# A change to a kernel

A Trainium2 kernel in Tile for eight cores. Each change is traced through the code before it is run; then its result is given, and at the end why.

## The inputs

From the reference program:

~~~python
D_MODEL = 4096
BATCH = 1
SEQ = 256
DEPTH = 1
D_MIX = D_MODEL
MLSTM_WIDTH = D_MIX // 2
MLSTM_HEADS = 4
MLSTM_V_DIM = MLSTM_WIDTH // MLSTM_HEADS
MLSTM_QK_DIM = MLSTM_V_DIM // 2
MLSTM_QK_WIDTH = MLSTM_HEADS * MLSTM_QK_DIM
MLSTM_CHUNK = 64
CONV_WIDTH = 4
NSA_WIDTH = D_MIX - MLSTM_WIDTH
NSA_HEAD_DIM = 128
NSA_HEADS = NSA_WIDTH // NSA_HEAD_DIM
NSA_KV_GROUPS = 4
NSA_HPG = NSA_HEADS // NSA_KV_GROUPS
NSA_KV_WIDTH = NSA_KV_GROUPS * NSA_HEAD_DIM
CMP_BLOCK = 32
CMP_STRIDE = 16
SLC_BLOCK = 64
SLC_TOP_N = 16
WINDOW = 512
QUERY_BLOCK = 64
FORCE_BONUS = 1000.0
REL_BUCKETS = 32
REL_MAX_EXACT = REL_BUCKETS // 2
REL_MAX_DISTANCE = 1024
RMS_EPS = 1e-6
NEG_LOGIT = -1e30
SPLIT_SIZES = (
    MLSTM_QK_WIDTH, MLSTM_QK_WIDTH, MLSTM_WIDTH, MLSTM_WIDTH, MLSTM_WIDTH,
    MLSTM_HEADS, MLSTM_HEADS,
    NSA_WIDTH,
    NSA_KV_WIDTH, NSA_KV_WIDTH,
    NSA_KV_WIDTH, NSA_KV_WIDTH,
    NSA_KV_WIDTH, NSA_KV_WIDTH,
    3 * NSA_HEADS,
    NSA_WIDTH,
)
def setup_float32(seed: int = 0) -> dict:
    key = jax.random.key(0)
    ks = jax.random.split(key, 16)
    nrm = jax.random.normal
    f32 = jnp.float32
    return {
        "x": nrm(ks[0], (BATCH, SEQ, D_MODEL), f32),
        "norm_gain": 1.0 + 0.02 * nrm(ks[1], (D_MODEL,), f32),
        "w_in": nrm(ks[2], (D_MODEL, IN_COLS), f32) * D_MODEL ** -0.5,
        "w_conv": nrm(ks[3], (CONV_WIDTH, 2 * MLSTM_QK_WIDTH), f32) * CONV_WIDTH ** -0.5,
        "b_igate": 0.1 * nrm(ks[4], (MLSTM_HEADS,), f32),
        "b_fgate": 3.0 + 0.5 * nrm(ks[5], (MLSTM_HEADS,), f32),
        "mlstm_norm_gain": 1.0 + 0.02 * nrm(ks[6], (MLSTM_WIDTH,), f32),
        "cmp_k_pos": 0.1 * nrm(ks[7], (CMP_BLOCK, NSA_HEAD_DIM), f32),
        "cmp_k_w1": nrm(ks[8], (CMP_BLOCK, NSA_HEAD_DIM, NSA_HEAD_DIM), f32) * (CMP_BLOCK * NSA_HEAD_DIM) ** -0.5,
        "cmp_k_w2": nrm(ks[9], (NSA_HEAD_DIM, NSA_HEAD_DIM), f32) * NSA_HEAD_DIM ** -0.5,
        "cmp_v_pos": 0.1 * nrm(ks[10], (CMP_BLOCK, NSA_HEAD_DIM), f32),
        "cmp_v_w1": nrm(ks[11], (CMP_BLOCK, NSA_HEAD_DIM, NSA_HEAD_DIM), f32) * (CMP_BLOCK * NSA_HEAD_DIM) ** -0.5,
        "cmp_v_w2": nrm(ks[12], (NSA_HEAD_DIM, NSA_HEAD_DIM), f32) * NSA_HEAD_DIM ** -0.5,
        "rel_bias": 0.5 * nrm(ks[13], (REL_BUCKETS, NSA_HEADS), f32),
        "w_out": nrm(ks[14], (D_MIX, D_MODEL), f32) * D_MIX ** -0.5,
        "final_norm_gain": 1.0 + 0.02 * nrm(ks[15], (D_MODEL,), f32),
    }
def setup_float32(seed=0):
    import zlib
    import numpy as np
    out = dict(_drawn_inputs(seed))
    spreads = {}
    factors = {'norm_gain': 3.787,
     'b_igate': 8.0,
     'mlstm_norm_gain': 7.184,
     'cmp_k_pos': 8.0,
     'cmp_k_w1': 2.716,
     'cmp_k_w2': 2.771,
     'cmp_v_pos': 5.289,
     'final_norm_gain': 2.826}
    for name, (base, spread) in spreads.items():
        noise = np.random.default_rng([zlib.crc32(name.encode()), seed]).standard_normal(out[name].shape)
        drawn = base * np.exp(spread * noise) if base else spread * noise
        out[name] = jnp.asarray(drawn.astype(out[name].dtype))
    for name, factor in factors.items():
        out[name] = (out[name] * factor).astype(out[name].dtype)
    return out
def setup_inputs():
    return {k: jnp.asarray(v).astype(jnp.bfloat16) for k, v in setup_float32(0).items()}
~~~

## The kernel

This version passes the check below. Parts that the changes do not touch are left out, as marked.

~~~python
import numpy as np
from concourse import bass, mybir
BF = mybir.dt.bfloat16
F32 = mybir.dt.float32
ACTF = mybir.ActivationFunctionType
ALU = mybir.AluOpType
AX = mybir.AxisListType
KT = 32
PADS = 10
KG = 4
EPS = 1e-6
NEG = -1e30
C_MQ, C_MK, C_MV, C_MO, C_MZ, C_MG = 0, 1024, 2048, 4096, 6144, 8192
C_AQ, C_CK, C_CV, C_SK, C_SV, C_WK, C_WV = 8200, 10248, 10760, 11272, 11784, 12296, 12808
C_AG, C_AZ = 13320, 13368
BUCKET_START = list(range(17)) + [21, 27, 35, 46, 59, 77, 99, 128, 166, 216]
def input_shard_spec():
    return {"w_out": (None, ("core_a", "core_b", "hbm"))}
def _bucket(d):
    b = 0
    for i, s in enumerate(BUCKET_START):
        if d >= s:
            b = i
    return b
def _bf16_consts():
    c = np.zeros((128, 256), np.float32)
    c[:, 0:128] = np.eye(128)
    c[:, 128:256] = np.eye(128)[::-1]
    return c
def _f32_consts():
    c = np.zeros((128, 768), np.float32)
    s = np.arange(128)[:, None]
    t = np.arange(256)[None, :]
    c[:, 0:256] = s <= t
    c[:, 256:512] = (s + 128) <= t
    c[:, 512:640] = np.eye(128)
    c[:, 640:768] = np.where(s > t[:, :128], 1e30, 0.0)
    return c
def _onehot():
    oh = np.zeros((32, 1024), np.float32)
    mk = np.zeros((4, 1024), np.float32)
    for u in range(512):
        for base, d in ((0, u - 255), (512, 255 - u)):
            if d < 0:
                mk[:, base + u] = NEG
            else:
                oh[_bucket(min(d, 255)), base + u] = 1.0
    return oh, mk
def _bf16(a):
    import ml_dtypes
    return np.ascontiguousarray(a).astype(ml_dtypes.bfloat16)
def kernel(tc, ins, outs):
# ... lines 53 to 74 left out
    dp = tc.tile_pool(name="dp", bufs=1, space=bass.MemoryType.DRAM)
    def ps_acc(name):
        return acc.tile([128, 512], F32, name=name, tag="acc")
    def ps_wk(name, dt=F32):
        n = 512 if dt == F32 else 1024
        return wk.tile([128, n], dt, name=name, tag="wk")
    with cp as cpool, sp as spool, accp as acc, zpp as zpl, wkp as wk, dp as dpool:
        def wtile(pool, name, bufs=4):
            return pool.tile([128, 8, 512], BF, name=name, tag="w", bufs=bufs)
        def wload(eng, dst, col, n, kg, a=0, b=8):
            r = kg * 1024
            return eng.dma_start(
                out=dst[:, a:b, :],
                in_=w_in[r + a * 128:r + b * 128, bass.ds(col, n)].rearrange("(j p) n -> p j n", p=128),
            )
        STEPS = ((0, 0, 4), (0, 4, 8), (1, 0, 4), (1, 4, 8), (2, 0, 8), (3, 0, 8))
        cb = cpool.tile([128, 256], BF, name="cb")
        ident = cb[:, 0:128]
        jrev = cb[:, 128:256]
        grow = cpool.tile([32, 128], BF, name="grow")
        nc.scalar.dma_start(out=grow[:], in_=ins["norm_gain"][:].rearrange("(j p) -> j p", p=128))
        nc.scalar.dma_start(out=cb[:], in_=cb_d[:, :])
        onesf = cpool.tile([128, 128], F32, name="onesf")
        nc.vector.memset(onesf[:], 1.0)
        mhalf = cpool.tile([128, 2], F32, name="mhalf")
        nc.vector.memset(mhalf[:], -0.5)
        gainT = cpool.tile([128, 32], F32, name="gainT")
        def gain_cols():
            gps = ps_wk("gps", BF)
            nc.tensor.transpose(gps[:, 0:32], grow[:], ident[0:32, 0:32])
            nc.vector.tensor_copy(out=gainT[:], in_=gps[:, 0:32])
        xr = cpool.tile([128, 2, 4096], BF, name="xr", tag="big16")
        xg = cpool.tile([128, KT, 256], BF, name="xg")
        ssq = cpool.tile([128, 2, KG], F32, name="ssq")
        def xload(kg):
            nc.sync.dma_start(
                out=xr[:, :, kg * 1024:(kg + 1) * 1024],
                in_=x[0, :, kg * 1024:(kg + 1) * 1024].rearrange("(i p) n -> p i n", p=128))
        def xpiece(kg):
            for half in range(2):
                tp = ps_wk("xtp", BF)
                for jj in range(4):
                    k = kg * 8 + half * 4 + jj
                    for i in range(2):
                        nc.tensor.transpose(tp[:, jj * 256 + i * 128:jj * 256 + (i + 1) * 128], xr[:, i, k * 128:(k + 1) * 128], ident)
                for jj in range(4):
                    k = kg * 8 + half * 4 + jj
                    src = tp[:, jj * 256:(jj + 1) * 256]
                    if jj % 2 == 0:
                        nc.vector.tensor_scalar(out=xg[:, k, :], in0=src, scalar1=gainT[:, k:k + 1], scalar2=None, op0=ALU.mult)
                    else:
                        nc.scalar.activation(out=xg[:, k, :], in_=src, func=ACTF.Copy, scale=gainT[:, k:k + 1])
        def xsq(kg):
            for i in range(2):
                sq = spool.tile([128, 1024], BF, name="sq", tag="sq", bufs=1)
                nc.scalar.activation(out=sq[:], in_=xr[:, i, kg * 1024:(kg + 1) * 1024], func=ACTF.Square, accum_out=ssq[:, i, kg:kg + 1])
        xload(0)
        pk = cpool.tile([128, 8, 512], BF, name="pk")
        nc.vector.memset(pk[:, 0, :], 0.0)
        nc.gpsimd.memset(pk[:, 1:8, :], 0.0)
        warm = pk[:, 0, :]
        with tc.manual_schedule(engines={mybir.EngineType.PE}):
            wps = ps_wk("warmps")
            for _ in range(9):
# ... lines 139 to 141 left out
        Y0 = cpool.tile([128, 4, 256], F32, name="Y0")
        wz = [cpool.tile([128, 8, 512], BF, name=f"wz{i}") for i in range(KG)]
        RB = cpool.tile([128, 256], F32, name="RB")
        rcol = cpool.tile([128, 2], F32, name="rcol")
        identf = cpool.tile([128, 128], F32, name="identf")
        nc.gpsimd.dma_start(out=identf[:], in_=cf_d[:, 512:640])
        def bcast_rows(col, name):
            dg = spool.tile([128, 2, 128], F32, name="dg" + name, tag="dg")
            for i in range(2):
                nc.vector.tensor_scalar(out=dg[:, i, :], in0=identf[:], scalar1=col[:, i:i + 1], scalar2=None, op0=ALU.mult)
            ps = ps_wk("bc" + name)
            nc.tensor.matmul(ps[:, 0:256], lhsT=onesf[:], rhs=dg[:].rearrange("p a b -> p (a b)"), start=True, stop=True)
            return ps
        def emit_rstd():
            mv = spool.tile([128, 2], F32, name="mv", bufs=1)
            nc.vector.tensor_reduce(out=mv[:], in_=ssq[:], axis=AX.X, op=ALU.add)
            nc.vector.tensor_scalar(out=mv[:], in0=mv[:], scalar1=1.0 / 4096, scalar2=EPS, op0=ALU.mult, op1=ALU.add)
            nc.scalar.activation(out=mv[:], in_=mv[:], func=ACTF.Sqrt)
            nc.vector.reciprocal(out=rcol[:], in_=mv[:])
            bps = bcast_rows(rcol, "r")
            nc.vector.tensor_copy(out=RB[:], in_=bps[:, 0:256])
        def cm_mms(ps, wt, kg, cols, first, last, j0=0, j1=8):
            for j in range(j0, j1):
                for ci, c in enumerate(cols):
                    p = ps[ci // 2]
                    m = nc.tensor.matmul(
                        p[:, (ci % 2) * 256:(ci % 2) * 256 + 256],
                        lhsT=wt[:, j, c:c + 128],
                        rhs=xg[:, kg * 8 + j, :],
                        start=(first and j == 0 and ci % 2 == 0),
                        stop=(last and j == 7 and (ci % 2 == 1 or ci == len(cols) - 1)),
                    )
                    if j == j0 and ci == 0:
                        m0 = m
            return m0
        def z_tile(q, name):
            ps = ps_acc(name)
            for kg in range(KG):
                cm_mms([ps], wz[kg], kg, [q * 128], kg == 0, kg == KG - 1)
            return ps
        z2ps = zpl.tile([128, 512], F32, name="z2ps")
        def z2_part(kg):
            cm_mms([z2ps], wz[kg], kg, [256], kg == 0, kg == KG - 1)
        yT = cpool.tile([128, 4, 256], BF, name="yT")
        wo4 = [cpool.tile([128, 8, 512], BF, name=f"wout{q}") for q in range(4)]
        w1 = [wo4[2 + i][:].rearrange("p a b -> p (a b)").rearrange("p (l e) -> p l e", e=128) for i in range(2)]
        xs = cpool.tile([128, 2, 512], BF, name="xs")
        fg = cpool.tile([128, 512], BF, name="fg")
        def load_wout(q):
            nc.sync.dma_start(out=wo4[q][:], in_=ins["w_out"][:, :].rearrange("(b q p) n -> p q b n", q=4, p=128)[:, q, :, :])
        def load_xs():
            nc.sync.dma_start(out=xs[:], in_=x[0, :, bass.ds(pid * 512, 512)].rearrange("(i p) n -> p i n", p=128))
            nc.sync.dma_start(out=fg[:], in_=ins["final_norm_gain"][bass.ds(pid * 512, 512)].partition_broadcast(128))
        G = cpool.tile([128, 4, 256], F32, name="G")
        rcv = cpool.tile([128, 8, 512], BF, name="rcv")
        def z_pre(q, ps):
            zs = spool.tile([128, 256], F32, name="zs", tag="zs")
            nc.vector.tensor_tensor(out=zs[:], in0=ps[:, 0:256], in1=RB[:], op=ALU.mult)
            th = spool.tile([128, 256], F32, name="zth", tag="zth")
            nc.scalar.activation(out=th[:], in_=zs[:], func=ACTF.Tanh, scale=0.5)
            nc.vector.scalar_tensor_tensor(out=G[:, q, :], in0=th[:], scalar=1.0, in1=zs[:], op0=ALU.add, op1=ALU.mult)
        def z_fin(q):
            nc.vector.tensor_tensor(out=yT[:, q, :], in0=G[:, q, :], in1=Y0[:, q, :], op=ALU.mult)
        wcol = cpool.tile([128, 20], F32, name="wcol")
        QT = cpool.tile([128, 4, 256], BF, name="QT")
        gg = cpool.tile([128, 2, 12], F32, name="gg")
        Bt = cpool.tile([128, 4, 256], BF, name="Bt")
        Bc = cpool.tile([15, 4, 256], BF, name="Bc")
        tm = cpool.tile([128, 2], F32, name="tm")
        w2 = cpool.tile([128, 2, 128], BF, name="w2")
        posT = cpool.tile([128, 2, 32], F32, name="posT")
        def mlstm_arm(ap):
            with tc.manual_schedule(engines={mybir.EngineType.PE, mybir.EngineType.Activation, mybir.EngineType.DVE}):
                gain_cols()
                xpiece(0)
            wg = ap.tile([128, KT, 8], BF, name="wg", bufs=1)
            nc.gpsimd.dma_start(out=wg[:], in_=w_in[:, C_MG:C_MG + 8].rearrange("(j p) n -> p j n", p=128))
            cf = ap.tile([128, 768], F32, name="cf", bufs=1)
            nc.gpsimd.dma_start(out=cf[:], in_=cf_d[:, :])
            U = [cf[:, 0:256], cf[:, 256:512]]
            pen = cf[:, 640:768]
            rows = ap.tile([20, 128], BF, name="rows", bufs=1)
            nc.gpsimd.dma_start(out=rows[0:8, :], in_=ins["w_conv"][:, bass.ds(h * 256, 256)].rearrange("w (a p) -> w a p", p=128))
            nc.gpsimd.dma_start(out=rows[8:16, :], in_=ins["w_conv"][:, bass.ds(h * 256 + 1024, 256)].rearrange("w (a p) -> w a p", p=128))
            nc.gpsimd.dma_start(out=rows[16:20, :], in_=ins["mlstm_norm_gain"][bass.ds(h * 512, 512)].rearrange("(a p) -> a p", p=128))
            bif = ap.tile([128, 2], BF, name="bif", bufs=1)
            nc.gpsimd.dma_start(out=bif[:, 0:1], in_=ins["b_igate"][bass.ds(h, 1)].partition_broadcast(128))
            nc.gpsimd.dma_start(out=bif[:, 1:2], in_=ins["b_fgate"][bass.ds(h, 1)].partition_broadcast(128))
            wqk = [wtile(ap, f"wqk{i}") for i in range(KG)]
            wv = [wtile(ap, f"wv{i}") for i in range(KG)]
            wo = [wtile(ap, f"wo{i}") for i in range(KG)]
            for kg, a, b in STEPS:
                wload(nc.sync, wqk[kg][:, :, 0:256], h * 256 + C_MQ, 256, kg, a, b)
                wload(nc.sync, wqk[kg][:, :, 256:512], h * 256 + C_MK, 256, kg, a, b)
                if kg < 3 and (a == 4 or kg == 2):
                    xload(kg + 1)
# ... lines 238 to 242 left out
                wload(nc.sync, wz[kg][:], h * 512 + C_MZ, 512, kg)
            load_xs()
            for q in range(4):
                load_wout(q)
            qk = [ps_acc("qk0"), ps_acc("qk1")]
            vps = [ps_acc("v0"), ps_acc("v1")]
            for kg in range(KG):
                cm_mms(qk, wqk[kg], kg, [0, 128, 256, 384], kg == 0, kg == KG - 1, 0, 4)
                if kg < 3:
                    xpiece(kg + 1)
                xsq(kg)
                cm_mms(qk, wqk[kg], kg, [0, 128, 256, 384], kg == 0, kg == KG - 1, 4, 8)
            gp = ps_wk("gp")
            for kg in range(KG):
                if kg == 1:
                    emit_rstd()
                for j in range(8):
                    k = kg * 8 + j
                    for i in range(2):
                        lt = xg[:, k, i * 128:(i + 1) * 128]
                        nc.tensor.matmul(vps[i][:], lhsT=lt, rhs=wv[kg][:, j, :], start=(k == 0), stop=(k == KT - 1))
                        nc.tensor.matmul(gp[:, i * 8:i * 8 + 8], lhsT=lt, rhs=wg[:, k, :], start=(k == 0 and i == 0), stop=(k == KT - 1 and i == 1))
            rps = ps_wk("rps", BF)
            nc.tensor.transpose(rps[:, 0:20], rows[:], ident[0:20, 0:20])
            nc.vector.tensor_copy(out=wcol[:], in_=rps[:, 0:20])
            gs = ap.tile([128, 2, 8], F32, name="gs", bufs=1)
            for i in range(2):
                nc.vector.tensor_scalar(out=gs[:, i, :], in0=gp[:, i * 8:i * 8 + 8], scalar1=rcol[:, i:i + 1], scalar2=None, op0=ALU.mult)
            ic = ap.tile([128, 2], F32, name="ic", bufs=1)
            fc = ap.tile([128, 2], F32, name="fc", bufs=1)
            nc.vector.tensor_tensor(out=ic[:].unsqueeze(2), in0=gs[:, :, bass.ds(h, 1)], in1=bif[:, 0:1].unsqueeze(1).to_broadcast([128, 2, 1]), op=ALU.add)
            nc.vector.tensor_tensor(out=fc[:].unsqueeze(2), in0=gs[:, :, bass.ds(h + 4, 1)], in1=bif[:, 1:2].unsqueeze(1).to_broadcast([128, 2, 1]), op=ALU.add)
            fa = ap.tile([128, 2], F32, name="fa", bufs=1)
            nc.scalar.activation(out=fa[:], in_=fc[:], func=ACTF.Abs)
            nc.scalar.activation(out=fa[:], in_=fa[:], func=ACTF.Exp, scale=-1.0)
            nc.scalar.activation(out=fa[:], in_=fa[:], func=ACTF.Ln, bias=1.0)
            nlf = ap.tile([128, 2], F32, name="nlf", bufs=1)
            nc.vector.scalar_tensor_tensor(out=nlf[:], in0=fc[:], scalar=0.0, in1=fa[:], op0=ALU.min, op1=ALU.subtract)
            nc.vector.tensor_scalar(out=nlf[:], in0=nlf[:], scalar1=-1.0, scalar2=None, op0=ALU.mult)
            ib = ap.tile([128, 2, 128], F32, name="ib", bufs=1)
            nb = ap.tile([128, 2, 128], F32, name="nb", bufs=1)
            for i in range(2):
                nc.vector.tensor_scalar(out=ib[:, i, :], in0=onesf[:], scalar1=ic[:, i:i + 1], scalar2=None, op0=ALU.mult)
                nc.vector.tensor_scalar(out=nb[:, i, :], in0=onesf[:], scalar1=nlf[:, i:i + 1], scalar2=None, op0=ALU.mult)
            aps = ps_wk("aps")
            nc.tensor.matmul(aps[:, 0:256], lhsT=nb[:, 0, :], rhs=U[0], start=True, stop=False)
            nc.tensor.matmul(aps[:, 0:256], lhsT=nb[:, 1, :], rhs=U[1], start=False, stop=False)
            nc.tensor.matmul(aps[:, 256:512], lhsT=nb[:, 0, :], rhs=U[0], start=False, stop=False)
            nc.tensor.matmul(aps[:, 256:512], lhsT=nb[:, 1, :], rhs=U[1], start=False, stop=False)
            nc.tensor.matmul(aps[:, 0:128], lhsT=ib[:, 0, :], rhs=identf[:], start=False, stop=False)
            nc.tensor.matmul(aps[:, 128:256], lhsT=ib[:, 1, :], rhs=identf[:], start=False, stop=True)
            acps = ps_wk("acps")
            nc.tensor.matmul(acps[:, 0:1], lhsT=U[0][:, 0:128], rhs=nlf[:, 0:1], start=True, stop=False)
# ... lines 296 to 299 left out
            acol = ap.tile([128, 2], F32, name="acol", bufs=1)
            nc.vector.tensor_copy(out=acol[:], in_=acps[:, 0:2])
            abc = ap.tile([128, 512], F32, name="abc", bufs=1)
            nc.vector.tensor_copy(out=abc[:], in_=aps[:])
            M = ap.tile([128, 256], F32, name="M", bufs=1)
            nc.vector.tensor_tensor_scan(out=M[:], data0=abc[:, 0:256], data1=abc[:, 0:256], initial=0.0, op0=ALU.max, op1=ALU.max)
            em = ap.tile([128, 256], F32, name="em", bufs=1)
            nc.vector.tensor_tensor(out=em[:], in0=abc[:, 256:512], in1=M[:], op=ALU.subtract)
            nc.scalar.activation(out=em[:], in_=em[:], func=ACTF.Exp)
            dt = ap.tile([128, 384], F32, name="dt", bufs=1)
            nc.vector.tensor_tensor(out=dt[:, 0:128], in0=M[:, 0:128], in1=pen, op=ALU.add)
            nc.vector.tensor_copy(out=dt[:, 128:256], in_=M[:, 128:256])
            nc.vector.tensor_tensor(out=dt[:, 256:384], in0=M[:, 128:256], in1=pen, op=ALU.add)
            nc.scalar.activation(out=dt[:, 0:256], in_=dt[:, 0:256], func=ACTF.Exp, scale=-1.0, bias=acol[:, 0:1])
            nc.scalar.activation(out=dt[:, 256:384], in_=dt[:, 256:384], func=ACTF.Exp, scale=-1.0, bias=acol[:, 1:2])
            qkT = ap.tile([128, 4, 256], BF, name="qkT", bufs=1)
            for ct in range(4):
                ci = ap.tile([128, 260], F32, name="ci", tag="ci")
                nc.vector.memset(ci[:, 0:4], 0.0)
                nc.vector.tensor_tensor(out=ci[:, 4:260], in0=qk[ct // 2][:, (ct % 2) * 256:(ct % 2) * 256 + 256], in1=RB[:], op=ALU.mult)
                cv = ap.tile([128, 256], F32, name="cv", tag="cv")
                def wc(w):
                    r = (0 if ct < 2 else 8) + w * 2 + ct % 2
                    return wcol[:, r:r + 1]
                nc.vector.tensor_scalar(out=cv[:], in0=ci[:, 4:260], scalar1=wc(3), scalar2=None, op0=ALU.mult)
                for w in range(3):
                    nc.vector.scalar_tensor_tensor(out=cv[:], in0=ci[:, w + 1:w + 257], scalar=wc(w), in1=cv[:], op0=ALU.mult, op1=ALU.add)
                th = ap.tile([128, 256], F32, name="cth", tag="cth")
                nc.scalar.activation(out=th[:], in_=cv[:], func=ACTF.Tanh, scale=0.5)
                nc.vector.scalar_tensor_tensor(out=qkT[:, ct, :], in0=th[:], scalar=1.0, in1=cv[:], op0=ALU.add, op1=ALU.mult)
            V = ap.tile([128, 2, 512], BF, name="V", bufs=1)
            for i in range(2):
                nc.scalar.activation(out=V[:, i, :], in_=vps[i][:], func=ACTF.Copy, scale=rcol[:, i:i + 1])
            sT = ps_wk("sT")
            for d in range(2):
# ... lines 335 to 337 left out
            pT = ap.tile([128, 384], BF, name="pT", bufs=1)
            nc.vector.scalar_tensor_tensor(out=pT[:], in0=sT[:, 0:384], scalar=1.0 / 64, in1=dt[:], op0=ALU.mult, op1=ALU.mult)
            onesb = ap.tile([128, 128], BF, name="onesb", bufs=1)
# ... lines 341 to 344 left out
            den = ap.tile([128, 256], F32, name="den", bufs=1)
            nc.scalar.activation(out=den[:], in_=qn[:, 0:256], func=ACTF.Abs)
            nc.vector.tensor_tensor(out=den[:], in0=den[:], in1=em[:], op=ALU.max)
            nc.vector.scalar_tensor_tensor(out=den[:], in0=den[:], scalar=4.0 * EPS, in1=den[:], op0=ALU.mult, op1=ALU.mult)
            num = Y0
            for q in range(4):
                nps = ps_wk("nps")
                nc.tensor.matmul(nps[:, 0:256], lhsT=V[:, 0, q * 128:(q + 1) * 128], rhs=pT[:, 0:256], start=True, stop=False)
                nc.tensor.matmul(nps[:, 128:256], lhsT=V[:, 1, q * 128:(q + 1) * 128], rhs=pT[:, 256:384], start=False, stop=True)
                nc.scalar.activation(out=num[:, q, :], in_=nps[:, 0:256], func=ACTF.Copy)
            op_ = [ps_acc("o0"), ps_acc("o1")]
            for kg in range(KG):
                cm_mms(op_, wo[kg], kg, [0, 128, 256, 384], kg == 0, kg == KG - 1)
            u2 = num
            sqb = ap.tile([128, 4, 256], BF, name="sqb", bufs=1)
            rr = ps_wk("rr")
            for q in range(4):
                os_ = ap.tile([128, 256], F32, name="os", tag="zs")
                nc.vector.tensor_tensor(out=os_[:], in0=op_[q // 2][:, (q % 2) * 256:(q % 2) * 256 + 256], in1=RB[:], op=ALU.mult)
                th = ap.tile([128, 256], F32, name="oth", tag="zth")
                nc.scalar.activation(out=th[:], in_=os_[:], func=ACTF.Tanh, scale=0.5)
                nc.vector.scalar_tensor_tensor(out=u2[:, q, :], in0=th[:], scalar=1.0, in1=num[:, q, :], op0=ALU.add, op1=ALU.mult)
                nc.scalar.activation(out=sqb[:, q, :], in_=u2[:, q, :], func=ACTF.Square)
                nc.tensor.matmul(rr[:, 0:256], lhsT=onesb[:], rhs=sqb[:, q, :], start=(q == 0), stop=(q == 3))
            vr = ap.tile([128, 256], F32, name="vr", bufs=1)
            nc.vector.scalar_tensor_tensor(out=vr[:], in0=rr[:, 0:256], scalar=1.0 / 512, in1=den[:], op0=ALU.mult, op1=ALU.add)
            RR = M
            nc.scalar.activation(out=RR[:], in_=vr[:], func=ACTF.Sqrt, scale=4.0)
            nc.vector.reciprocal(out=RR[:], in_=RR[:])
            for q in range(4):
                nc.vector.scalar_tensor_tensor(out=Y0[:, q, :], in0=Y0[:, q, :], scalar=wcol[:, 16 + q:17 + q], in1=RR[:], op0=ALU.mult, op1=ALU.mult)
            with tc.manual_schedule(engines={mybir.EngineType.PE}):
                mz = [z_tile(0, "mz")]
                mz1 = ps_acc("mz")
                mz.append(mz1)
                for kg in range(KG):
                    cm_mms([mz1], wz[kg], kg, [128], kg == 0, kg == KG - 1)
                    if kg == 1:
                        tc.mark_branch_hint_location("skip_n2", role, [mybir.EngineType.PE])
                for kg in range(3):
                    z2_part(kg)
            for q in range(2):
                z_pre(q, mz[q])
                z_fin(q)
        def nsa_arm(ap):
            with tc.manual_schedule(engines={mybir.EngineType.PE, mybir.EngineType.Activation, mybir.EngineType.DVE}):
                gain_cols()
                xpiece(0)
            oh = ap.tile([32, 1024], BF, name="oh", bufs=1)
            nc.scalar.dma_start(out=oh[:], in_=oh_d[:, :])
            bm = ap.tile([4, 1024], BF, name="bm", bufs=1)
            nc.scalar.dma_start(out=bm[:], in_=mk_d[:, :])
            rbias = ap.tile([32, 4], BF, name="rbias", bufs=1)
            nc.scalar.dma_start(out=rbias[:], in_=ins["rel_bias"][:, bass.ds(h * 4, 4)])
            nc.gpsimd.dma_start(out=tm[:], in_=tm_d[:, :])
            pos = ap.tile([32, 2, 128], BF, name="pos", bufs=1)
            for i, nme in enumerate(("k", "v")):
                nc.gpsimd.dma_start(out=w2[:, i, :], in_=ins[f"cmp_{nme}_w2"][:, :])
                nc.gpsimd.dma_start(out=pos[:, i, :], in_=ins[f"cmp_{nme}_pos"][:, :])
            wg = ap.tile([128, KT, 12], BF, name="wg", bufs=1)
            nc.gpsimd.dma_start(out=wg[:], in_=w_in[:, bass.ds(h * 12 + C_AG, 12)].rearrange("(j p) n -> p j n", p=128))
            wa = [wtile(ap, f"wa{i}", 5) for i in range(KG)]
            wbp = [ap.tile([128, 2, 8, 256], BF, name=f"wb{i}", tag="w", bufs=5) for i in range(2)]
            wb = [wbp[kg // 2][:, kg % 2, :, :] for kg in range(KG)]
            wq = [wtile(ap, f"wq{i}", 5) for i in range(KG)]
            for kg, a, b in STEPS:
                wload(nc.sync, wa[kg][:], h * 768 + hodd * 256 + C_CK, 512, kg, a, b)
                wload(nc.sync, wb[kg], h * 768 - hodd * 512 + (C_CK + 512), 256, kg, a, b)
                if kg < 3 and (a == 4 or kg == 2):
                    xload(kg + 1)
# ... lines 415 to 417 left out
            def bias_tables():
                bv = ap.tile([4, 1024], BF, name="bv", bufs=1)
                for i in range(2):
                    bps = ps_wk("bvp")
                    nc.tensor.matmul(bps[0:4, :], lhsT=rbias[:], rhs=oh[:, i * 512:(i + 1) * 512], start=True, stop=True)
                    nc.vector.tensor_tensor(out=bv[:, i * 512:(i + 1) * 512], in0=bps[0:4, :], in1=bm[:, i * 512:(i + 1) * 512], op=ALU.add)
                bvd = dpool.tile([4, 1024], BF, name="bvd")
                nc.gpsimd.dma_start(out=bvd[:], in_=bv[:])
                ba = bvd[:]
                nc.gpsimd.dma_start(out=Bt[:], in_=bass.AP(ba.tensor, ba.offset + 512, [[1, 128], [1024, 4], [1, 256]]))
                nc.gpsimd.dma_start(out=Bc[:], in_=bass.AP(ba.tensor, ba.offset, [[16, 15], [1024, 4], [1, 256]]))
            aps = [ps_acc("a0"), ps_acc("a1"), ps_acc("a2")]
            for kg in range(KG):
                xsq(kg)
                cm_mms(aps[0:2], wa[kg], kg, [0, 128, 256, 384], kg == 0, kg == KG - 1)
                if kg < 3:
                    xpiece(kg + 1)
                else:
                    emit_rstd()
                cm_mms(aps[2:3], wb[kg], kg, [0, 128], kg == 0, kg == KG - 1)
                if kg == 0:
                    bias_tables()
            kvs = ap.tile([128, 6, 256], BF, name="kvs", bufs=1)
            for ci in range(6):
                nc.vector.tensor_tensor(out=kvs[:, ci, :], in0=aps[ci // 2][:, (ci % 2) * 256:(ci % 2) * 256 + 256], in1=RB[:], op=ALU.mult)
            pko = pk[:].rearrange("p (g two) f -> p g two f", two=2)[:, :, 1, :]
            nc.gpsimd.tensor_copy(out=pko[:, :, 0:256], in_=kvs[:, 0:4, :])
            for g in range(2):
                nc.gpsimd.tensor_copy(out=pko[:, g * 2:g * 2 + 2, 256:512], in_=kvs[:, 4:6, :])
            pps = ps_wk("pps", BF)
            for i in range(2):
# ... lines 449 to 454 left out
            rhalf = ap.tile([128, 2], F32, name="rhalf", bufs=1)
            nc.vector.tensor_scalar(out=rhalf[:], in0=rcol[:], scalar1=0.5, scalar2=None, op0=ALU.mult)
            for i in range(2):
                nc.scalar.activation(out=gg[:, i, :], in_=gp[:, i * 12:i * 12 + 12], func=ACTF.Tanh, scale=rhalf[:, i:i + 1])
            nc.vector.tensor_scalar(out=gg[:], in0=gg[:], scalar1=1.0, scalar2=None, op0=ALU.add)
            qps = [ps_acc("q0"), ps_acc("q1")]
            for kg in range(KG):
                m = cm_mms(qps, wq[kg], kg, [0, 128, 256, 384], kg == 0, kg == KG - 1)
                if kg == 2:
                    tc.add_manual_dep(
                        wzl[2].ins, m.ins.name,
                        mybir.DependencyInfo(mybir.DependencyClass.Sync, mybir.DependencyReason.DATA),
                        reason="the exchange goes first")
            for hd in range(4):
                nc.vector.scalar_tensor_tensor(out=QT[:, hd, :], in0=qps[hd // 2][:, (hd % 2) * 256:(hd % 2) * 256 + 256], scalar=128.0 ** -0.5, in1=RB[:], op0=ALU.mult, op1=ALU.mult)
        def nsa_end(ap):
            for i, nme in enumerate(("cmp_k_w1", "cmp_v_w1")):
                nc.sync.dma_start(out=w1[i], in_=ins[nme][:, :, :].rearrange("l d e -> d l e"))
            load_xs()
# ... lines 474 to 476 left out
            wkT = ap.tile([128, 256], BF, name="wkT", bufs=1)
            nc.vector.tensor_copy(out=wkT[:].unsqueeze(1), in_=rcv[:, bass.ds(hhi * 2 + 5, 1), 256:512])
            cvT = ap.tile([128, 256], BF, name="cvT", bufs=1)
# ... lines 480 to 482 left out
            Vt = ap.tile([128, 2, 2, 128], BF, name="Vt", bufs=1)
            def vturn():
                vp = ps_wk("vp", BF)
                for i in range(2):
                    for b, sl in ((0, 5), (1, 7)):
                        nc.tensor.transpose(vp[:, (i * 2 + b) * 128:(i * 2 + b + 1) * 128], rcv[:, sl, i * 128:(i + 1) * 128], ident)
                nc.vector.tensor_copy(out=Vt[:].rearrange("p a b d -> p (a b d)"), in_=vp[:, 0:512])
            PT = ap.tile([128, 2, 3, 4, 128], BF, name="PT", bufs=1)
            units = [(b, i, hds) for b in range(2) for i, hds in ((0, (0, 1, 2, 3)), (1, (0, 1)), (1, (2, 3)))]
            Ps = {}
            def score(u):
# ... lines 494 to 496 left out
                S = ps_acc("S")
                for n, hd in enumerate(hds):
                    o = S[:, n * w:(n + 1) * w]
                    nc.tensor.matmul(o, lhsT=QT[:, hd, i * 128:(i + 1) * 128], rhs=KTt[b][:, 0:w], start=True, stop=False)
                    nc.tensor.matmul(o, lhsT=jrev, rhs=Bt[:, hd, 256 - w:256], start=False, stop=True)
                nm = ap.tile([128, 4], F32, name="nm", tag="nm", bufs=4)
                nc.vector.tensor_reduce(out=nm[:, 0:nh], in_=S[:].rearrange("p (h s) -> p h s", h=nh), axis=AX.X, op=ALU.max, negate=True)
                P = ap.tile([128, 512], BF, name="P", tag="P", bufs=3)
                sm = ap.tile([128, 4], F32, name="sm", tag="sm", bufs=4)
# ... lines 506 to 512 left out
            def turn(u):
# ... lines 514 to 516 left out
                P = Ps.pop(u)
# ... lines 518 to 527 left out
            def zpart(q, kg):
                if kg == 0:
                    zps[q] = ps_acc("az")
                cm_mms([zps[q]], wz[kg], kg, [q * 128], kg == 0, kg == KG - 1)
            hT = [None, None]
            cpTs = []
            def blocks():
                for i in range(2):
                    cpT = ap.tile([128, 32, 15], BF, name="cpT", tag="cpT")
                    ca = cts[i]
                    win = bass.AP(ca.tensor, ca.offset, [list(ca.ap[0]), [1, 32], [16, 15]])
                    nc.vector.tensor_tensor(out=cpT[:], in0=win, in1=posT[:, i, :].unsqueeze(2).to_broadcast([128, 32, 15]), op=ALU.add)
                    cpTs.append(cpT)
            def hidden(i):
                hp = ps_wk("hp")
                for l in range(32):
                    nc.tensor.matmul(hp[:, 0:15], lhsT=w1[i][:, l, :], rhs=cpTs[i][:, l, :], start=(l == 0), stop=(l == 31))
                hth = ap.tile([128, 15], F32, name="hth", tag="hth")
                nc.scalar.activation(out=hth[:], in_=hp[:, 0:15], func=ACTF.Tanh, scale=0.5)
                nc.vector.tensor_scalar(out=hth[:], in0=hth[:], scalar1=0.5, scalar2=0.5, op0=ALU.mult, op1=ALU.add)
                ht = ap.tile([128, 15], BF, name="ht", tag="ht")
                nc.vector.tensor_tensor(out=ht[:], in0=hp[:, 0:15], in1=hth[:], op=ALU.mult)
                hT[i] = ht
            kcT = ap.tile([128, 15], BF, name="kcT", bufs=1)
            vc = ap.tile([15, 128], BF, name="vc", bufs=1)
            def second(i):
                kvp = ps_wk("kvp")
                if i == 0:
                    nc.tensor.matmul(kvp[:, 0:15], lhsT=w2[:, 0, :], rhs=hT[0][:], start=True, stop=True)
                    nc.vector.tensor_copy(out=kcT[:], in_=kvp[:, 0:15])
                else:
                    nc.tensor.matmul(kvp[0:15, 0:128], lhsT=hT[1][:], rhs=w2[:, 1, :], start=True, stop=True)
                    nc.vector.tensor_copy(out=vc[:], in_=kvp[0:15, 0:128])
            Pcb = ap.tile([128, 8, 16], BF, name="Pcb", bufs=1)
            def cscore():
# ... lines 563 to 569 left out
                cm = ap.tile([128, 8], F32, name="cm", bufs=1)
                nc.vector.tensor_reduce(out=cm[:], in_=Scv, axis=AX.X, op=ALU.max)
                Pc = ap.tile([128, 8, 16], F32, name="Pc", bufs=1)
                nc.vector.tensor_tensor(out=Pc[:, :, 0:15], in0=Scv, in1=cm[:].unsqueeze(2).to_broadcast([128, 8, 15]), op=ALU.subtract)
                nc.scalar.activation(out=Pc[:, :, 0:15], in_=Pc[:, :, 0:15], func=ACTF.Exp)
                cs = ap.tile([128, 8], F32, name="cs", bufs=1)
# ... lines 576 to 580 left out
            PcT = ap.tile([15, 8, 128], BF, name="PcT", bufs=1)
            def cturn():
                ctp = ps_wk("ctp", BF)
                for a in range(8):
                    nc.tensor.transpose(ctp[0:15, a * 128:(a + 1) * 128], Pcb[:, a, 0:15], ident)
                nc.vector.tensor_copy(out=PcT[:], in_=ctp[0:15, :].rearrange("p (a t) -> p a t", a=8))
# ... lines 587 to 637 left out
        MS = {mybir.EngineType.SP}
        MP = {mybir.EngineType.SP, mybir.EngineType.PE}
        with tc.If(role == 1) as cmp:
            with tc.sbuf_pool(name="apn", bufs=2) as ap:
                with tc.manual_schedule(engines=MP):
                    nsa_arm(ap)
        with cmp.Else():
            with tc.sbuf_pool(name="apm", bufs=2) as ap:
                with tc.manual_schedule(engines=MS):
                    mlstm_arm(ap)
        with tc.collective(replica_groups=[list(range(8))], shared_outs=[rcv[:]], sems=1) as cc:
            inc = cc.remote_dma_broadcast_einops(rcv[:], pk[:], remote_sem=cc.sems[0], rearrange="R P S F -> S P R F")
            cc.wait_inc(cc.sems[0], inc, acquire=[rcv[:]])
            trig = [cc.last_trigger]
        with tc.If(role == 0, label="skip_n2", preferred_fallthrough_block=False) as cmp2:
            pass
        with cmp2.Else():
            with tc.sbuf_pool(name="apn2", bufs=2, reuse_waits="tile") as ap:
                with tc.manual_schedule(engines=MP):
                    nsa_end(ap)
        with tc.sbuf_pool(name="fp", bufs=1, reuse_waits="tile") as fpool:
            every = cpool.tile([128, 4, 8, 256], BF, name="every", tag="big16")
            pay = [cpool.tile([128, w], F32, name=f"pay{i}") for i, w in enumerate((258, 130, 130))]
            pieces = ((0, 0, 512), (1, 0, 256), (1, 256, 512))
            fin = [fpool.tile([128, 8, w], F32, name=f"fin{i}") for i, w in enumerate((258, 130, 130))]
            with tc.manual_schedule(engines={mybir.EngineType.PE}):
                with tc.collective(replica_groups=[list(range(8))], shared_outs=[every[:]], sems=3) as cc:
                    s01, s2, s3 = cc.sems
                    cc.remote_dma_broadcast_einops(every[:, 0:2, :, :], yT[:, 0:2, :], remote_sem=s01, repeat="R p q f -> S p q R f")
                    cc.wait_inc(s01, 16, acquire=[every[:, 0:2, :, :]])
                    for q, s in ((2, s2), (3, s3)):
                        if q == 2:
                            z2_part(3)
                        z_pre(q, z2ps if q == 2 else z_tile(3, "z3"))
                        z_fin(q)
                        cc.remote_dma_broadcast_einops(every[:, q, :, :], yT[:, q, :], remote_sem=s, repeat="R p f -> S p R f")
                        cc.wait_inc(s, 16, acquire=[every[:, q, :, :]])
                fps = [ps_acc("f0"), ps_acc("f1a"), ps_acc("f1b")]
                def out_mms(n, q):
                    i, a, b = pieces[n]
                    if q == 0:
                        nc.tensor.matmul(fps[n][:, 0:b - a], lhsT=ident, rhs=xs[:, i, a:b], start=True, stop=False)
                    for r in range(8):
                        blk = r // 2 if r % 2 == 0 else 4 + r // 2
                        nc.tensor.matmul(fps[n][:, 0:b - a], lhsT=every[:, q, r, i * 128:(i + 1) * 128], rhs=wo4[q][:, blk, a:b], start=False, stop=(q == 3 and r == 7))
                for n in range(3):
                    for q in range(4):
                        out_mms(n, q)
            with tc.collective(replica_groups=[list(range(8))], shared_outs=[f[:] for f in fin], sems=3) as cc:
                for n, (i, a, b) in enumerate(pieces):
                    w = b - a
                    yo = fps[n][:, 0:w]
                    junk = fpool.tile([128, w], BF, name=f"junk{n}")
                    nc.scalar.activation(out=junk[:], in_=yo, func=ACTF.Square, scale=1.0 / 64, accum_out=pay[n][:, w // 2:w // 2 + 1])
                    nc.vector.tensor_tensor(out=pay[n][:, 0:w // 2].bitcast(BF), in0=yo, in1=fg[:, a:b], op=ALU.mult)
                    nc.vector.memset(pay[n][:, w // 2 + 1:w // 2 + 2], 0.0)
                    cc.remote_dma_broadcast_einops(fin[n][:], pay[n][:], remote_sem=cc.sems[n], repeat="R p f -> S p R f")
                    cc.wait_inc(cc.sems[n], 16, acquire=[fin[n][:]])
            ss = [fpool.tile([128, 1], F32, name=f"ss{n}") for n in range(3)]
            for n, (i, a, b) in enumerate(pieces):
                w = b - a
                nc.vector.tensor_reduce(out=ss[n][:], in_=fin[n][:, :, w // 2:w // 2 + 1], axis=AX.XY, op=ALU.add)
                if n == 1:
                    continue
                if n == 2:
                    nc.vector.scalar_tensor_tensor(out=ss[2][:], in0=ss[2][:], scalar=EPS, in1=ss[1][:], op0=ALU.add, op1=ALU.add)
                else:
                    nc.vector.tensor_scalar(out=ss[n][:], in0=ss[n][:], scalar1=EPS, scalar2=None, op0=ALU.add)
                rs = fpool.tile([128, 1], F32, name=f"rs{n}")
                nc.gpsimd.tensor_tensor(out=rs[:], in0=ss[n][:], in1=mhalf[:, 0:1], op=ALU.pow)
                ov = out[0, i * 128:(i + 1) * 128, :].rearrange("p (a b) -> p a b", a=8)
                if n == 0:
                    plan = ((0, 0, 3, False, nc.sync), (0, 3, 5, True, nc.scalar), (0, 5, 8, False, nc.sync))
                else:
                    plan = ((1, 0, 4, False, nc.sync), (2, 0, 3, True, nc.scalar), (1, 4, 8, False, nc.sync), (2, 3, 8, False, nc.sync))
                for m, r0, r1, onact, eng in plan:
                    _, ma, mb = pieces[m]
                    v = fin[m][:, r0:r1, 0:(mb - ma) // 2].bitcast(BF)
                    if onact:
                        nc.scalar.activation(out=v, in_=v, func=ACTF.Copy, scale=rs[:])
                    else:
                        nc.vector.tensor_scalar(out=v, in0=v, scalar1=rs[:], scalar2=None, op0=ALU.mult)
                    eng.dma_start(out=ov[:, r0:r1, ma:mb], in_=v)
~~~

## The check

Each version is built for the chip and then run in the instruction-level simulator with its race detector on. The run must end, and the outputs must be finite and agree with the reference within bounds. A version can fail by a data race, a semaphore race, a deadlock, NaN or inf, wrong values, a read of memory that it has not written, or a refusal by the build. The simulator fills memory that was never written with NaN and refuses most reads of bytes that still belong to an earlier tile. Tile gives a tile its slot at its first write; tiles of one tag take their slots in the order in which the code first writes them, while other ready work may be reordered; a deadlock over slots is found when the kernel is built.

## Change 1, to the kernel above

~~~diff
--- before.py
+++ after.py
@@ -210,8 +210,9 @@
         tm = cpool.tile([128, 2], F32, name="tm")
         w2 = cpool.tile([128, 2, 128], BF, name="w2")
         posT = cpool.tile([128, 2, 32], F32, name="posT")
+        M3 = {mybir.EngineType.PE, mybir.EngineType.Activation, mybir.EngineType.DVE}
         def mlstm_arm(ap):
-            with tc.manual_schedule(engines={mybir.EngineType.PE, mybir.EngineType.Activation, mybir.EngineType.DVE}):
+            with tc.manual_schedule(engines=M3):
                 gain_cols()
                 xpiece(0)
             wg = ap.tile([128, KT, 8], BF, name="wg", bufs=1)
@@ -246,12 +247,13 @@
                 load_wout(q)
             qk = [ps_acc("qk0"), ps_acc("qk1")]
             vps = [ps_acc("v0"), ps_acc("v1")]
-            for kg in range(KG):
-                cm_mms(qk, wqk[kg], kg, [0, 128, 256, 384], kg == 0, kg == KG - 1, 0, 4)
-                if kg < 3:
-                    xpiece(kg + 1)
-                xsq(kg)
-                cm_mms(qk, wqk[kg], kg, [0, 128, 256, 384], kg == 0, kg == KG - 1, 4, 8)
+            with tc.manual_schedule(engines=M3):
+                for kg in range(KG):
+                    cm_mms(qk, wqk[kg], kg, [0, 128, 256, 384], kg == 0, kg == KG - 1, 0, 4)
+                    if kg < 3:
+                        xpiece(kg + 1)
+                    xsq(kg)
+                    cm_mms(qk, wqk[kg], kg, [0, 128, 256, 384], kg == 0, kg == KG - 1, 4, 8)
             gp = ps_wk("gp")
             for kg in range(KG):
                 if kg == 1:
@@ -262,6 +264,8 @@
                         lt = xg[:, k, i * 128:(i + 1) * 128]
                         nc.tensor.matmul(vps[i][:], lhsT=lt, rhs=wv[kg][:, j, :], start=(k == 0), stop=(k == KT - 1))
                         nc.tensor.matmul(gp[:, i * 8:i * 8 + 8], lhsT=lt, rhs=wg[:, k, :], start=(k == 0 and i == 0), stop=(k == KT - 1 and i == 1))
+            hold = ap.tile([128, 2], F32, name="hold", bufs=1)
+            nc.gpsimd.tensor_copy(out=hold[:], in_=rcol[:])
             rps = ps_wk("rps", BF)
             nc.tensor.transpose(rps[:, 0:20], rows[:], ident[0:20, 0:20])
             nc.vector.tensor_copy(out=wcol[:], in_=rps[:, 0:20])
@@ -387,7 +391,7 @@
                 z_pre(q, mz[q])
                 z_fin(q)
         def nsa_arm(ap):
-            with tc.manual_schedule(engines={mybir.EngineType.PE, mybir.EngineType.Activation, mybir.EngineType.DVE}):
+            with tc.manual_schedule(engines=M3):
                 gain_cols()
                 xpiece(0)
             oh = ap.tile([32, 1024], BF, name="oh", bufs=1)
@@ -427,16 +431,17 @@
                 nc.gpsimd.dma_start(out=Bt[:], in_=bass.AP(ba.tensor, ba.offset + 512, [[1, 128], [1024, 4], [1, 256]]))
                 nc.gpsimd.dma_start(out=Bc[:], in_=bass.AP(ba.tensor, ba.offset, [[16, 15], [1024, 4], [1, 256]]))
             aps = [ps_acc("a0"), ps_acc("a1"), ps_acc("a2")]
-            for kg in range(KG):
-                xsq(kg)
-                cm_mms(aps[0:2], wa[kg], kg, [0, 128, 256, 384], kg == 0, kg == KG - 1)
-                if kg < 3:
-                    xpiece(kg + 1)
-                else:
-                    emit_rstd()
-                cm_mms(aps[2:3], wb[kg], kg, [0, 128], kg == 0, kg == KG - 1)
-                if kg == 0:
-                    bias_tables()
+            with tc.manual_schedule(engines=M3):
+                for kg in range(KG):
+                    cm_mms(aps[0:2], wa[kg], kg, [0, 128, 256, 384], kg == 0, kg == KG - 1)
+                    if kg < 3:
+                        xpiece(kg + 1)
+                    xsq(kg)
+                    if kg == 3:
+                        emit_rstd()
+                    cm_mms(aps[2:3], wb[kg], kg, [0, 128], kg == 0, kg == KG - 1)
+                    if kg == 0:
+                        bias_tables()
             kvs = ap.tile([128, 6, 256], BF, name="kvs", bufs=1)
             for ci in range(6):
                 nc.vector.tensor_tensor(out=kvs[:, ci, :], in0=aps[ci // 2][:, (ci % 2) * 256:(ci % 2) * 256 + 256], in1=RB[:], op=ALU.mult)
@@ -657,9 +662,9 @@
                     nsa_end(ap)
         with tc.sbuf_pool(name="fp", bufs=1, reuse_waits="tile") as fpool:
             every = cpool.tile([128, 4, 8, 256], BF, name="every", tag="big16")
-            pay = [cpool.tile([128, w], F32, name=f"pay{i}") for i, w in enumerate((258, 130, 130))]
-            pieces = ((0, 0, 512), (1, 0, 256), (1, 256, 512))
-            fin = [fpool.tile([128, 8, w], F32, name=f"fin{i}") for i, w in enumerate((258, 130, 130))]
+            pay = [cpool.tile([128, w], BF, name=f"pay{i}") for i, w in enumerate((516, 324, 196))]
+            pieces = ((0, 0, 512), (1, 0, 320), (1, 320, 512))
+            fin = [fpool.tile([128, 8, w], BF, name=f"fin{i}") for i, w in enumerate((516, 324, 196))]
             with tc.manual_schedule(engines={mybir.EngineType.PE}):
                 with tc.collective(replica_groups=[list(range(8))], shared_outs=[every[:]], sems=3) as cc:
                     s01, s2, s3 = cc.sems
@@ -688,15 +693,15 @@
                     w = b - a
                     yo = fps[n][:, 0:w]
                     junk = fpool.tile([128, w], BF, name=f"junk{n}")
-                    nc.scalar.activation(out=junk[:], in_=yo, func=ACTF.Square, scale=1.0 / 64, accum_out=pay[n][:, w // 2:w // 2 + 1])
-                    nc.vector.tensor_tensor(out=pay[n][:, 0:w // 2].bitcast(BF), in0=yo, in1=fg[:, a:b], op=ALU.mult)
-                    nc.vector.memset(pay[n][:, w // 2 + 1:w // 2 + 2], 0.0)
+                    nc.scalar.activation(out=junk[:], in_=yo, func=ACTF.Square, scale=1.0 / 64, accum_out=pay[n][:, w:w + 2].bitcast(F32))
+                    nc.vector.tensor_tensor(out=pay[n][:, 0:w], in0=yo, in1=fg[:, a:b], op=ALU.mult)
+                    nc.vector.memset(pay[n][:, w + 2:w + 4], 0.0)
                     cc.remote_dma_broadcast_einops(fin[n][:], pay[n][:], remote_sem=cc.sems[n], repeat="R p f -> S p R f")
                     cc.wait_inc(cc.sems[n], 16, acquire=[fin[n][:]])
             ss = [fpool.tile([128, 1], F32, name=f"ss{n}") for n in range(3)]
             for n, (i, a, b) in enumerate(pieces):
                 w = b - a
-                nc.vector.tensor_reduce(out=ss[n][:], in_=fin[n][:, :, w // 2:w // 2 + 1], axis=AX.XY, op=ALU.add)
+                nc.vector.tensor_reduce(out=ss[n][:], in_=fin[n][:, :, w:w + 2].bitcast(F32), axis=AX.XY, op=ALU.add)
                 if n == 1:
                     continue
                 if n == 2:
@@ -712,7 +717,7 @@
                     plan = ((1, 0, 4, False, nc.sync), (2, 0, 3, True, nc.scalar), (1, 4, 8, False, nc.sync), (2, 3, 8, False, nc.sync))
                 for m, r0, r1, onact, eng in plan:
                     _, ma, mb = pieces[m]
-                    v = fin[m][:, r0:r1, 0:(mb - ma) // 2].bitcast(BF)
+                    v = fin[m][:, r0:r1, 0:mb - ma]
                     if onact:
                         nc.scalar.activation(out=v, in_=v, func=ACTF.Copy, scale=rs[:])
                     else:
~~~

### Trace

1. The hunks in order, without judgement.
   - `M3` names the set {PE, Activation, DVE}. The two `gain_cols(); xpiece(0)` blocks take it in place of the literal set.
   - `mlstm_arm`: the qk loop is wrapped in `manual_schedule(engines=M3)`. It touches `qk` (tag "acc"), `xtp` (tag "wk"), `sq` and `ssq`.
   - `mlstm_arm`: new tile `hold` [128, 2] F32, written by `nc.gpsimd.tensor_copy` from `rcol`.
   - `nsa_arm`: the a-loop is wrapped in M3, `xsq(kg)` moves after `xpiece(kg + 1)`, and `emit_rstd()` follows `xsq(3)`.
   - `pay` and `fin` become BF with widths 516, 324, 196. `pieces` 1 and 2 become columns 0:320 and 320:512.
   - The sum of squares moves to `pay[n][:, w:w + 2].bitcast(F32)`, with the memset at `w + 2:w + 4`. The reduce reads `fin[n][:, :, w:w + 2].bitcast(F32)`, and `v` is `0:mb - ma`.

2. Does replacing the literal by `M3` change anything? The members are equal, and `M3` is assigned before both functions are called. Nothing changes.

3. Can fixed order on three engines close a cycle in the mlstm qk loop?
   - kg=0. PE: 16 matmuls of j 0..3 into `qk`, transposes of `xpiece(1)` half 0, then half 1, then j 4..7. DVE: two evacuations per half (jj 0, 2). ACT: two per half (jj 1, 3), then two Squares of `xsq(0)`.
   - Suppose "wk" had a single slot. Half 1's first transpose would then wait for half 0's evacuations, which head the remaining DVE and ACT work and need only half 0's transposes. There is no cycle even then, so the unseen slot count does not matter here.
   - kg=2: `xpiece(3)` needs `xload(3)`. On SP the order is STEPS (2, 0, 8), then `xload(3)`, then `wqk3`. The four `wqk` tiles fill the four "w" slots without a reuse wait, so no load in STEPS waits for the loop.
   - kg=3: no `xpiece`; `xsq(3)` writes `ssq[:, i, 3:4]`. `sq` has one buffer, but only ACT writes it, in order.
   - The later `wv` loads wait for `wqk` releases, which wait for loop matmuls, all of which have their inputs queued ahead. The order is acyclic.

4. In mlstm, are `ssq` and `rcol` complete where read? `emit_rstd()` comes in the gp loop at kg==1, after the whole qk loop, so all eight `ssq` cells have writers traced earlier. The tracked read-after-write edge closes this.

5. `hold`: who writes `rcol`? `nc.vector.reciprocal(out=rcol[:], in_=mv[:])` in `emit_rstd`, traced before the copy. Both operands are in SBUF and F32, so GpSimd may take them; its bar is on PSUM.
   - Could the copy block GpSimd so that `rcol` never comes? `rcol` needs `ssq`, hence `xr` (SP loads) and the ACT Squares. The ACT order before those needs `gainT`, `ident` and `xtp`. `grow` and `cb` come by `nc.scalar.dma_start`, and the warm operand `pk[:, 0, :]` is a DVE memset. The only GpSimd input near it, `identf`, feeds `bcast_rows`, after the reciprocal. No path leads back.
   - `hold` has no reader. Its release depends on its one writer, and no other printed tile of that arm carries its name. It adds 8 bytes before padding.

6. `nsa_arm`, first trip. PE: `a0`/`a1` matmuls of kg 0, `xpiece(1)` transposes, `a2` matmuls, then two `bvp` matmuls. ACT: evacuations, `xsq(0)`. DVE: evacuations, then two adds with `bm`.
   - Suspicion: `oh`, `bm` and `rbias` are loaded from the ACT queue. If ACT sat at the `xpiece(2)` evacuation before issuing them, PE would stop at `bvp` and never reach those transposes. Can that order be emitted?
   - `bvp` depends on the `oh` DMA. The PE order puts `bvp` before the `xpiece(2)` transposes, and those come before ACT's evacuation. Any order that respects these edges places the DMA first on ACT. The DMAs are also traced before the loop. No such order arises.
   - `bvp` takes "wk" slots in code order after the `xtp` tiles of `xpiece(1)`, whose readers are already ahead on DVE and ACT. The slots come free.

7. The "w" slots of that arm, five in all: `wa0`, `wb0`, `wa1`, `wa2`, `wb1` fill them, and `wa3` waits for `wa0`, read last by the kg 0 matmuls. `xload(3)` precedes `wa3` on SP, so `xpiece(3)` at kg 2 is not held. PE order of these matmuls is unchanged and reaches them.

8. Last trip, kg=3: `a0`/`a1`, no `xpiece`, `xsq(3)`, `emit_rstd()`, then `a2`.
   - The `ssq` reduce follows the last Square. DVE then scales, ACT takes Sqrt, DVE the reciprocal and two `dg` rows, PE the `bc` matmul, DVE the copy to `RB`. Each engine's next instruction waits only on work already behind it.
   - Moving `xsq` later changes no reader: nothing reads `ssq` before `emit_rstd`. `RB` is first read in the `kvs` loop, afterwards.

9. Payload widths. n=0: w=512, 512+4=516. n=1: w=320, 324. n=2: w=192, 196.
   - Writers of n=2: columns 0:192 by the product, 192:194 by the accumulator, 194:196 by the memset. All 196 are written, so the broadcast sends no unwritten byte. The same sums hold for 324 and 516.
   - Bytes per partition: 1032, 648, 392, a total of 2072. Before: 1032+520+520 = 2072. `fin` is eight times each, also equal.

10. Are the F32 views legal? The byte offsets are 1024, 640 and 384, all multiples of 4.
    - In `fin`, the R step is 516, 324 or 196 BF elements: 258, 162 or 98 words, all whole. The last dim of two BF becomes one F32, so the reduce sees [128, 8, 1] and XY gives [128, 1].
    - The Trainium skill's SBUF page requires an operand to start at a multiple of its element size, and these do if the tile base is 4-byte aligned, which the padding gives.
    - The accumulator output is still F32, so precision is not lowered. Its bytes are disjoint from the product's and the memset's.

11. Rows of 392 bytes: the Trainium skill's DMA page says that below 512 B the SDMA does read-modify-write, in its line on line-rate. Eight senders write neighbouring rows of `fin[2]` in one partition, where the old rows had 520 bytes. The page states this as a rate rule and names lost bytes only for accumulating or overlapping writes; these rows are disjoint. It remains a hardware doubt, not a shown fault.

12. The broadcast and wait lines are unchanged: one semaphore per piece, `wait_inc(cc.sems[n], 16)`, both sides BF of the same shape but for `fin[n]`'s axis of eight senders.

13. Output. `fps[1][:, 0:320]` and `fps[2][:, 0:192]` each stay in one 2 KiB bank. `xs[:, 1, 320:512]`, `fg` and `wo4` share that slice.
    - `plan` for n=2: piece 1 rows 0:4 and 4:8, piece 2 rows 0:3 and 3:8. `v` widths 320 and 192 match `ov[:, r0:r1, ma:mb]`, so rows 128..255 are covered once.
    - `ss[2]` adds `ss[1]` and EPS, so the row's 512 local columns count once per core. In-place scaling touches 0:w and leaves the sums alone.

14. Weighing. No printed line gives a cycle, a stale read or a wrong index. The riskiest new access is the F32 view of BF pairs in `fin`, closed by the even steps of step 10 and the full writes of step 9. What remains is how the builder widens a strided view, and nested fixed orders around the lines left out. The forecast is a pass.

Verdict before the run: it passes the check (chance of passing: 86 in 100).

### Result

The version produced NaN or inf.

~~~text
concourse.bass_interp.WorkerFailure: Worker process crashed during simulation: 2 (exit code 1), 8 (exit code 1)
Worker 2 raised bass_rust.NonfiniteError: pay0_2145 has 1 nan elements, 0.0015140503875968993%
(The other workers' errors are in this exception's `raised`, and on stderr.)
~~~

## Trying a fix

The message is worker 2's; worker 8's text is not shown. Its share is 1 of 66048, which is 128 * 516: one BF element of the whole `pay[0]`. The Square writes an fp32 sum into `pay[n][:, w:w + 2].bitcast(F32)`. The broadcast then reads `pay[n][:]` as BF, so the sum's low mantissa half counts as a number. With bits 7 to 14 all ones and another of bits 0 to 6 set, that half is a BF NaN although the sum is finite. The line `pay = ... BF` set it off; `pay[1]` and `pay[2]` share it. A repair can carry whole words: an F32 word over two finite products takes its exponent from the upper one. F32 carriers reuse the view forms that passed, keep the exact sum and keep the 320/192 split.

~~~diff
--- before.py
+++ after.py
@@ -663,7 +663,7 @@
         with tc.sbuf_pool(name="fp", bufs=1, reuse_waits="tile") as fpool:
             every = cpool.tile([128, 4, 8, 256], BF, name="every", tag="big16")
-            pay = [cpool.tile([128, w], BF, name=f"pay{i}") for i, w in enumerate((516, 324, 196))]
+            pay = [cpool.tile([128, w], F32, name=f"pay{i}") for i, w in enumerate((258, 162, 98))]
             pieces = ((0, 0, 512), (1, 0, 320), (1, 320, 512))
-            fin = [fpool.tile([128, 8, w], BF, name=f"fin{i}") for i, w in enumerate((516, 324, 196))]
+            fin = [fpool.tile([128, 8, w], F32, name=f"fin{i}") for i, w in enumerate((258, 162, 98))]
             with tc.manual_schedule(engines={mybir.EngineType.PE}):
                 with tc.collective(replica_groups=[list(range(8))], shared_outs=[every[:]], sems=3) as cc:
@@ -694,7 +694,7 @@
                     yo = fps[n][:, 0:w]
                     junk = fpool.tile([128, w], BF, name=f"junk{n}")
-                    nc.scalar.activation(out=junk[:], in_=yo, func=ACTF.Square, scale=1.0 / 64, accum_out=pay[n][:, w:w + 2].bitcast(F32))
-                    nc.vector.tensor_tensor(out=pay[n][:, 0:w], in0=yo, in1=fg[:, a:b], op=ALU.mult)
-                    nc.vector.memset(pay[n][:, w + 2:w + 4], 0.0)
+                    nc.scalar.activation(out=junk[:], in_=yo, func=ACTF.Square, scale=1.0 / 64, accum_out=pay[n][:, w // 2:w // 2 + 1])
+                    nc.vector.tensor_tensor(out=pay[n][:, 0:w // 2].bitcast(BF), in0=yo, in1=fg[:, a:b], op=ALU.mult)
+                    nc.vector.memset(pay[n][:, w // 2 + 1:w // 2 + 2], 0.0)
                     cc.remote_dma_broadcast_einops(fin[n][:], pay[n][:], remote_sem=cc.sems[n], repeat="R p f -> S p R f")
                     cc.wait_inc(cc.sems[n], 16, acquire=[fin[n][:]])
@@ -702,5 +702,5 @@
             for n, (i, a, b) in enumerate(pieces):
                 w = b - a
-                nc.vector.tensor_reduce(out=ss[n][:], in_=fin[n][:, :, w:w + 2].bitcast(F32), axis=AX.XY, op=ALU.add)
+                nc.vector.tensor_reduce(out=ss[n][:], in_=fin[n][:, :, w // 2:w // 2 + 1], axis=AX.XY, op=ALU.add)
                 if n == 1:
                     continue
@@ -718,5 +718,5 @@
                 for m, r0, r1, onact, eng in plan:
                     _, ma, mb = pieces[m]
-                    v = fin[m][:, r0:r1, 0:mb - ma]
+                    v = fin[m][:, r0:r1, 0:(mb - ma) // 2].bitcast(BF)
                     if onact:
                         nc.scalar.activation(out=v, in_=v, func=ACTF.Copy, scale=rs[:])
~~~

Every word sent is now the fp32 sum, a zero, or a pair whose upper BF is a finite product, so no finite value can read as NaN. The widths 258, 162 and 98 hold w // 2 product words, one sum and one zero, and total the same bytes as before. The new split and fixed orders stay. The remaining risk is a fault in the final exchange or output that the stop at `pay0` hid; the view forms themselves passed earlier, so a pass is likely. Chance of passing: 93 in 100.

The patched version passed the check.

The run confirms that F32 carriers end the NaN report with the 320/192 split and the fixed orders kept; it was not made on a chip. The patch only quiets the check: the product, sum and zero keep their bytes, and the broadcast moves the same ones. It gives up the BF declarations of `pay` and `fin`. Viewing both sides of the broadcast as F32 is another place to mend. No hunk was tested alone.

## Why change 1 failed

The simulator refused a BF element of `pay[0]` that was NaN only because half of a finite fp32 sum was read as a number. The message's share and the passing run with unchanged bytes bear this out. The message names no instruction; that the send is the access that met the NaN is inferred, since it alone takes the whole tile as BF. Before the change, the broadcast took each sum whole, as F32, and each pair of finite products as one finite word.

On a chip only the checker objects: the copy has one dtype on both sides, and the reduce reads the sum as F32.

The trace in hindsight. Step 12 closed the broadcast with "both sides BF of the same shape", as if equal dtypes settled it, and did not ask what the changed dtype of `pay` made of the sum. The false conclusion is the pass forecast in step 14. Steps 9 and 10 looked at the sum's columns, but asked about coverage, alignment and precision. The stated check, which lists NaN or inf among the ways to fail, and the F32 `accum_out` view beside a send of `pay[n][:]` were enough to see it.

Step 14 named the F32 view in `fin` as riskiest; the BF view of `pay` in the send was the one. Step 11's doubt about 392-byte rows stands equally in the patched version, which moves the same bytes.

To carry over. When a buffer packs two dtypes and its declared dtype narrows, check every whole-tile access, copies and broadcasts included, for how the wider field's low half reads in the narrower dtype under a checker that rejects NaN.
